# A change to a kernel

A Trainium2 kernel in Tile for eight cores. Each change is traced through the code before it is run; then its result is given, and at the end why.

## The inputs

From the reference program:

~~~python
D_MODEL = 1024
BATCH = 1
SEQ = 2048
DEPTH = 1
N_MIXERS = 2
HEAD_DIM = 64
MIX_WIDTH = 3 * D_MODEL // 4
MEM_WIDTH = D_MODEL - MIX_WIDTH
MEM_HEADS = 4
MEM_HEAD_DIM = MEM_WIDTH // MEM_HEADS
MEM_TOKENS = 256
RWKV_HEADS = MIX_WIDTH // HEAD_DIM
DECAY_LORA = 64
ICLR_LORA = 64
GATE_LORA = 128
RWKV_COLS = 3 * MIX_WIDTH + DECAY_LORA + ICLR_LORA + GATE_LORA
RWKV_IN = RWKV_COLS + MEM_WIDTH
DIFF_HEADS = MIX_WIDTH // (2 * HEAD_DIM)
DIFF_IN = 3 * MIX_WIDTH + MEM_WIDTH
D_FF = 4 * D_MODEL
N_RWKV_LAYERS = (DEPTH + N_MIXERS - 1) // N_MIXERS
N_DIFF_LAYERS = DEPTH // N_MIXERS
Q_BLOCK = 128
RMS_EPS = 1e-6
GN_EPS = 64e-5
kernel_name = "rwkv7_diffattn_alibi_memxattn_hybrid"
~~~

The reference program's inputs, by name, type and shape, before any split over the cores:

~~~text
x: bfloat16 [1, 2048, 1024]
mem: bfloat16 [1, 256, 1024]
norm_mix_g: bfloat16 [1, 1024]
norm_ffn_g: bfloat16 [1, 1024]
w_out: bfloat16 [1, 1024, 1024]
w_ff1: bfloat16 [1, 1024, 4096]
w_ff2: bfloat16 [1, 4096, 1024]
mem_norm_g: bfloat16 [1024]
w_mem_kv: bfloat16 [1024, 512]
mem_q_norm_g: bfloat16 [1, 64]
mem_k_norm_g: bfloat16 [1, 64]
rw_in: bfloat16 [1, 1024, 2816]
rw_mu: bfloat16 [1, 2560]
rw_w0: bfloat16 [1, 768]
rw_w2: bfloat16 [1, 64, 768]
rw_a0: bfloat16 [1, 768]
rw_a2: bfloat16 [1, 64, 768]
rw_g2: bfloat16 [1, 128, 768]
rw_k_k: bfloat16 [1, 768]
rw_k_a: bfloat16 [1, 768]
rw_r_k: bfloat16 [1, 12, 64]
rw_lnx_g: bfloat16 [1, 768]
rw_lnx_b: bfloat16 [1, 768]
df_in: bfloat16 [0, 1024, 2560]
df_q_norm_g: bfloat16 [0, 2, 64]
df_k_norm_g: bfloat16 [0, 2, 64]
df_lq1: bfloat16 [0, 64]
df_lk1: bfloat16 [0, 64]
df_lq2: bfloat16 [0, 64]
df_lk2: bfloat16 [0, 64]
df_subln_g: bfloat16 [0, 128]
~~~

## The kernel

This version passes the check below.

~~~python
import numpy as np
import ml_dtypes
import concourse.bass as bass
from concourse import mybir
BF = mybir.dt.bfloat16
F32 = mybir.dt.float32
A = mybir.AluOpType
AF = mybir.ActivationFunctionType
AX = mybir.AxisListType
P = 128
CW = float(np.exp(-0.5))
GROUPS = [list(range(8))]
def input_shard_spec():
    return {}
def _const_table():
    p = np.arange(128)
    q = p % 64
    c64 = np.arange(64)
    cols = []
    pos = {}
    def add(name, arr):
        pos[name] = (sum(a.shape[1] for a in cols), arr.shape[1])
        cols.append(arr.astype(np.float32))
    add("ident", np.eye(128))
    add("bones", (p[:, None] // 64) == (p[None, :] // 64))
    add("cmat", np.eye(128) - ((p[:, None] // 64) == (p[None, :] // 64)) / 64.0)
    i2 = q[:, None] == c64[None, :]
    add("i2", i2)
    st = q[:, None] < c64[None, :]
    inc = q[:, None] <= c64[None, :]
    low = q[:, None] > c64[None, :]
    add("mbt", np.concatenate([-1.0 * st, -1.0 * inc], axis=1))
    add("mkt", np.concatenate([1.0 * st, 1.0 * inc], axis=1))
    add("mab", -1.0 * low)
    def lev(m):
        return ((q[:, None] // m) % 2 == 1) & ((c64[None, :] // m) == (q[:, None] // m) - 1)
    l1 = lev(1)
    l1t = ((c64[None, :] // 1) % 2 == 1) & ((q[:, None]) == c64[None, :] - 1)
    add("m1", np.concatenate([l1, l1t], axis=1))
    add("mlev", np.concatenate([lev(m) for m in (2, 4, 8, 16, 32)], axis=1))
    rs = np.ones((128, 64))
    rs[:, 0] = 0.0
    add("reset", rs)
    add("ones", np.ones((128, 128)))
    return np.concatenate(cols, axis=1).astype(ml_dtypes.bfloat16), pos
def kernel(tc, ins, outs):
    nc = tc.nc
    out = outs[0]
    TOK = 256
    NCH = 4
    NG = 3
    HS = (slice(0, 64), slice(64, 128))
    tab, pos = _const_table()
    tab_d = nc.inline_tensor(tab, name="ctab")
    flag_np = np.ones((8, 128), np.float32)
    flag_np[0, :] = 0.0
    flag_d = nc.inline_tensor(flag_np, name="cflag")
    cst_p = tc.sbuf_pool(name="cst", bufs=1)
    wts_p = tc.sbuf_pool(name="wts", bufs=8)
    ps_p = tc.psum_pool(name="ps", bufs=1)
    cst, wts, psp = cst_p.__enter__(), wts_p.__enter__(), ps_p.__enter__()
    grp_p = tc.sbuf_pool(name="grp", bufs=2)
    grp = grp_p.__enter__()
    PB = {"z": 2, "m": 2, "c0": 1, "c1": 1, "c2": 1, "c3": 1}
    def ps(shape, dt=F32, name="ps", tag="m"):
        return psp.tile(shape, dt, tag=tag, name=name, bufs=PB[tag])
    SHARE = {}
    for names, tag, n in (
        ("sw lnk", "f2", 2), ("kp rbm", "kp", 2),
        ("xsq memt memT wlo ev", "t4", 5),
        ("hb junk pr pT lnm wpr lny Xall xh", "t2", 5),
        ("kr y", "kr", 2), ("sq ysq sqm", "sq", 2), ("rn rry", "rn", 2), ("kka g", "kka", 2),
    ):
        for nm in names.split():
            SHARE[nm] = (tag, n)
    def G(name, shape, dt=BF, bufs=2):
        tag, bufs = SHARE.get(name, (name, bufs))
        return grp.tile(list(shape), dt, tag=tag, name=name, bufs=bufs)
    def nosync(a, b):
        tc.add_manual_dep(a.ins, b.ins.name, mybir.DependencyInfo(mybir.DependencyClass.NoSync, mybir.DependencyReason.DATA), reason="table")
    pre = {}
    def act(stage, *args, **kw):
        i = nc.scalar.activation(*args, **kw)
        if stage is not None:
            nosync(i, pre[stage])
        return i
    pid_sp = nc.sync.partition_id()
    x_in = ins["x"][0]
    pre["ln0"] = nc.scalar.preload_act_table_set("natural_log_exp_and_others")
    xt = [cst.tile([P, 1024], BF, name="x%d" % a) for a in range(2)]
    xh = G("xh", (2, 1024))
    nc.gpsimd.memset(xh[:], 0.0)
    ct = cst.tile([P, tab.shape[1]], BF, name="ct")
    nc.scalar.dma_start(out=ct[:], in_=tab_d[:, :])
    for a in range(2):
        nc.sync.dma_start(out=xt[a][:], in_=x_in[bass.ds(pid_sp * TOK + a * 128, 128), :])
    xblk = x_in.rearrange("(b p) d -> b p d", p=128)
    nc.sync.dma_start(out=xh[0:1, :], in_=xblk[bass.ds((pid_sp * 2 + 15) % 16, 1), 127, :])
    def C(name):
        o, n = pos[name]
        return ct[:, o:o + n]
    ident = C("ident")
    i2 = C("i2")
    vpos = {}
    vt = [cst.tile([P, 128], BF, name="vt%d" % i) for i in range(2)]
    nrow = [0, 0]
    for i in range(2):
        nc.gpsimd.memset(vt[i][:], 0.0)
    def vload(i, name, ap, n, eng):
        vpos[name] = (i, nrow[i])
        eng.dma_start(out=vt[i][nrow[i]:nrow[i] + n, :], in_=ap)
        nrow[i] += n
    r128 = lambda ap: ap.rearrange("(j p) -> j p", p=128)
    vload(0, "gmix", r128(ins["norm_mix_g"][0]), 8, nc.scalar)
    vload(0, "mu", r128(ins["rw_mu"][0]), 20, nc.scalar)
    vload(0, "w0", r128(ins["rw_w0"][0]), 6, nc.scalar)
    vload(0, "a0", r128(ins["rw_a0"][0]), 6, nc.scalar)
    fl = cst.tile([P, 1], F32, name="fl")
    nc.sync.dma_start(out=fl[:], in_=flag_d[bass.ds(pid_sp, 1), :].rearrange("a p -> p a"))
    vload(1, "kk", r128(ins["rw_k_k"][0]), 6, nc.gpsimd)
    vload(1, "ka", r128(ins["rw_k_a"][0]), 6, nc.gpsimd)
    vload(1, "rk", ins["rw_r_k"][0].rearrange("(j two) d -> j (two d)", two=2), 6, nc.gpsimd)
    vload(1, "lg", r128(ins["rw_lnx_g"][0]), 6, nc.gpsimd)
    vload(1, "lb", r128(ins["rw_lnx_b"][0]), 6, nc.gpsimd)
    vload(1, "gffn", r128(ins["norm_ffn_g"][0]), 8, nc.gpsimd)
    vload(1, "gmem", r128(ins["mem_norm_g"]), 8, nc.gpsimd)
    for m, src in (("mq", "mem_q_norm_g"), ("mk", "mem_k_norm_g")):
        vpos[m] = (1, nrow[1])
        for hh in range(2):
            nc.gpsimd.dma_start(out=vt[1][nrow[1]:nrow[1] + 1, hh * 64:hh * 64 + 64], in_=ins[src][0:1, :])
        nrow[1] += 1
    rw = ins["rw_in"][0].rearrange("(k p) c -> p k c", p=128)
    rwt = {}
    def load_rw(g):
        t = wts.tile([P, 8, 256], BF, tag="w4k", name="rw%d" % g)
        nc.sync.dma_start(out=t[:], in_=rw[:, :, g * 256:g * 256 + 256])
        rwt[g] = t
    load_rw(9)
    w2t = cst.tile([P, 768], BF, name="w2a2")
    nc.sync.dma_start(out=w2t[0:64, :], in_=ins["rw_w2"][0])
    nc.sync.dma_start(out=w2t[64:128, :], in_=ins["rw_a2"][0])
    g2t = cst.tile([P, 768], BF, name="g2")
    for g in range(NG):
        for g0 in (3, 0, 6):
            load_rw(g0 + g)
        if g == 0:
            nc.sync.dma_start(out=g2t[:], in_=ins["rw_g2"][0])
    load_rw(10)
    memt = G("memt", (P, 2, 1024), bufs=1)
    nc.sync.dma_start(out=memt[:], in_=ins["mem"][0].rearrange("(a p) d -> p a d", p=128))
    wkv = ins["w_mem_kv"].rearrange("(k p) c -> p k c", p=128)
    wkvt = []
    for g in range(2):
        t = wts.tile([P, 8, 256], BF, tag="w4k", name="wkv%d" % g)
        nc.sync.dma_start(out=t[:], in_=wkv[:, :, g * 256:g * 256 + 256])
        wkvt.append(t)
    wov = ins["w_out"][0].rearrange("(g b p) c -> g p b c", b=2, p=128)
    wot = [None] * 4
    for g in (3, 0, 1, 2):
        t = wts.tile([P, 2, 1024], BF, tag="w4k", name="wo%d" % g)
        nc.sync.dma_start(out=t[:], in_=wov[g])
        wot[g] = t
    f1v = ins["w_ff1"][0].rearrange("(k p) c -> p k c", p=128)
    ff1t = []
    for g in range(16):
        t = wts.tile([P, 8, 256], BF, tag="w4k", name="ffa%d" % g)
        nc.sync.dma_start(out=t[:], in_=f1v[:, :, g * 256:g * 256 + 256])
        ff1t.append(t)
    vec = [None, None]
    def load_vec(i):
        pv = ps([P, nrow[i]], BF, name="pv", tag="z")
        nc.tensor.transpose(pv[:], vt[i][0:nrow[i], :], ident[0:nrow[i], 0:nrow[i]])
        v = cst.tile([P, nrow[i]], F32, name="vec%d" % i)
        nc.vector.tensor_copy(v[:], pv[:])
        vec[i] = v
    def Vr(name, n):
        i, c = vpos[name]
        return vec[i][:, c:c + n]
    def V(name, j):
        i, c = vpos[name]
        return vec[i][:, c + j:c + j + 1]
    eps = cst.tile([P, 3], F32, name="eps")
    nc.gpsimd.memset(eps[:, 0:1], 1e-6)
    nc.gpsimd.memset(eps[:, 1:2], 64e-5)
    nc.gpsimd.memset(eps[:, 2:3], float(15.0 * np.log(2.0)))
    rz = cst.tile([P, 512], BF, name="rz")
    nc.gpsimd.tensor_copy(rz[:].rearrange("p (a b) -> p a b", a=8), C("reset")[:, None, :].to_broadcast([P, 8, 64]))
    def transpose_raw(dst, src, eng):
        rows = src.shape[0]
        pt = ps([P, 8, rows], BF, name="ptr", tag="z")
        for k in range(8):
            nc.tensor.transpose(pt[:, k, :], src[:, k * 128:k * 128 + 128], ident[0:rows, 0:rows])
        if eng is nc.scalar:
            nc.scalar.copy(dst, pt[:])
        else:
            nc.vector.tensor_copy(dst, pt[:])
    def rstd_bcast(rb, src, n, stage):
        sq = G("xsq", (P, 8, n), bufs=1)
        nc.vector.tensor_tensor(sq[:], src, src, A.mult)
        pm = ps([P, n], name="pms", tag="z")
        for k in range(8):
            nc.tensor.matmul(pm[:], lhsT=C("ones"), rhs=sq[:, k, :], start=(k == 0), stop=(k == 7))
        act(stage, rb, pm[:], AF.Ln, bias=eps[:, 0:1], scale=1.0 / 1024)
        return act(stage, rb, rb, AF.Exp, scale=-0.5)
    xT = cst.tile([P, 8, 258], BF, name="xT")
    hT = cst.tile([P, 8, 258], BF, name="hT")
    rb = cst.tile([P, 258], F32, name="rb")
    transpose_raw(xT[:, :, 2:130], xt[0][:], nc.scalar)
    transpose_raw(xT[:, :, 130:258], xt[1][:], nc.vector)
    xhT = cst.tile([P, 8, 2], BF, name="xhT")
    transpose_raw(xhT[:], xh[:], nc.vector)
    nc.gpsimd.tensor_copy(xT[:, :, 1:2], xhT[:, :, 0:1])
    last_exp = rstd_bcast(rb[:, 1:258], xT[:, :, 1:258], 257, "ln0")
    load_vec(0)
    omu = cst.tile([P, 20], F32, name="omu")
    nc.vector.tensor_scalar(omu[:], Vr("mu", 20), -1.0, 1.0, A.mult, A.add)
    nc.vector.tensor_tensor(rb[:, 1:2], rb[:, 1:2], fl[:], A.mult)
    for k in range(8):
        nc.vector.scalar_tensor_tensor(hT[:, k, 1:258], xT[:, k, 1:258], V("gmix", k), rb[:, 1:258], A.mult, A.mult)
    def proj(ctile, dst):
        pz = ps([P, 257], name="pz", tag="z")
        w = rwt[ctile // 2]
        o = (ctile % 2) * 128
        for k in range(8):
            nc.tensor.matmul(pz[:], lhsT=w[:, k, o:o + 128], rhs=hT[:, k, 1:258], start=(k == 0), stop=(k == 7))
        tmp = G("sh", (P, TOK), bufs=3)
        act(None, tmp[:], pz[:, 0:TOK], AF.Copy, scale=V("mu", ctile))
        nc.vector.scalar_tensor_tensor(dst, pz[:, 1:257], omu[:, ctile:ctile + 1], tmp[:], A.mult, A.add)
    lo = cst.tile([P, 2, TOK], BF, name="lora")
    for i in range(2):
        proj(18 + i, lo[:, i, :])
    pre["sig"] = nc.scalar.preload_act_table_set("sigmoid_and_others")
    nosync(pre["sig"], last_exp)
    sigs = []
    sigs.append(act("sig", lo[0:64, 0, :], lo[0:64, 0, :], AF.Tanh))
    css, as_ = [], []
    for g in range(NG):
        pw = ps([P, 2, TOK], name="pw", tag="z")
        pw2 = ps([P, 2, TOK], name="pw2", tag="z")
        for i in range(2):
            j = 2 * g + i
            nc.tensor.matmul(pw[:, i, :], lhsT=w2t[0:64, j * 128:j * 128 + 128], rhs=lo[0:64, 0, :], start=True, stop=True)
        for i in range(2):
            j = 2 * g + i
            nc.tensor.matmul(pw2[:, i, :], lhsT=w2t[64:128, j * 128:j * 128 + 128], rhs=lo[64:128, 0, :], start=True, stop=True)
        sw = G("sw", (P, 2, TOK), F32)
        a_ = G("a", (P, 2, TOK), bufs=3)
        for i in range(2):
            sigs.append(act("sig", sw[:, i, :], pw[:, i, :], AF.Sigmoid, bias=V("w0", 2 * g + i)))
        for i in range(2):
            sigs.append(act("sig", a_[:, i, :], pw2[:, i, :], AF.Sigmoid, bias=V("a0", 2 * g + i)))
        cs = G("cs", (P, 2, TOK), F32, bufs=3)
        nc.vector.tensor_tensor_scan(cs[:].rearrange("p a b -> p (a b)"), rz[:], sw[:].rearrange("p a b -> p (a b)"), 0.0, A.mult, A.add)
        css.append(cs)
        as_.append(a_)
    sigs.append(act("sig", lo[:, 1, :], lo[:, 1, :], AF.Sigmoid))
    pre["ln1"] = nc.scalar.preload_act_table_set("natural_log_exp_and_others")
    for i in sigs:
        nosync(pre["ln1"], i)
    load_vec(1)
    oka = cst.tile([P, 6], F32, name="oka")
    nc.vector.tensor_scalar(oka[:], Vr("ka", 6), -1.0, 1.0, A.mult, A.add)
    rkb = cst.tile([P, 6, 128], BF, name="rkb")
    for j in range(6):
        nc.gpsimd.tensor_scalar(rkb[:, j, :], C("bones"), V("rk", j), None, A.mult)
    f8 = lambda t: t[:].rearrange("p j (c t) -> p (j c) t", c=NCH)
    f1 = lambda t: t[:].rearrange("p a b -> p (a b)")
    SH = (P, 2, TOK)
    SU = (P, 8, 64)
    D = [dict() for _ in range(NG)]
    def prep(g):
        d = D[g]
        k_, r_, v_ = G("k", SH), G("r", SH), G("v", SH)
        for i in range(2):
            proj(6 + 2 * g + i, k_[:, i, :])
        for i in range(2):
            proj(2 * g + i, r_[:, i, :])
        for i in range(2):
            proj(12 + 2 * g + i, v_[:, i, :])
        cs, a_ = css[g], as_[g]
        Ew = G("Ew", (P, 8, 66))
        nc.gpsimd.memset(Ew[:, :, 0:2], 1.0)
        act("ln1", Ew[:, :, 2:66], f8(cs), AF.Exp, scale=-CW)
        Ei = G("Ei", SU)
        act("ln1", Ei[:], f8(cs), AF.Exp, scale=CW)
        kr = G("kr", SH)
        for i in range(2):
            nc.vector.tensor_scalar(kr[:, i, :], k_[:, i, :], V("kk", 2 * g + i), None, A.mult)
        sq = G("sq", SH)
        nc.vector.tensor_tensor(sq[:], kr[:], kr[:], A.mult)
        pss = ps([P, 512], name="pss", tag="z")
        nc.tensor.matmul(pss[:], lhsT=C("bones"), rhs=f1(sq), start=True, stop=True)
        lnk = G("lnk", (P, 512), F32)
        nc.vector.tensor_scalar(lnk[:], pss[:], 1e-24, float(2.0 ** 30), A.max, A.mult)
        act("ln1", lnk[:], lnk[:], AF.Ln)
        rn = G("rn", SH)
        act("ln1", f1(rn), lnk[:], AF.Exp, scale=-0.5, bias=eps[:, 2:3])
        kk = G("kkn", SH)
        nc.vector.tensor_tensor(kk[:], kr[:], rn[:], A.mult)
        AR = G("AR", (P, 8, 2, 64))
        nc.vector.tensor_tensor(AR[:, :, 0, :], f8(kk), Ew[:, :, 1:65], A.mult)
        kka = G("kka", SH)
        nc.vector.tensor_tensor(kka[:], kk[:], a_[:], A.mult)
        Bt = G("Bt", SU)
        nc.vector.tensor_tensor(Bt[:], f8(kka), Ei[:], A.mult)
        nc.vector.tensor_tensor(AR[:, :, 1, :], f8(r_), Ew[:, :, 2:66], A.mult)
        for i in range(2):
            j = 2 * g + i
            nc.vector.tensor_scalar(a_[:, i, :], a_[:, i, :], V("ka", j), oka[:, j:j + 1], A.mult, A.add)
        kp = G("kp", SH)
        nc.vector.tensor_tensor(kp[:], k_[:], a_[:], A.mult)
        Kt = G("Kt", SU)
        nc.vector.tensor_tensor(Kt[:], f8(kp), Ei[:], A.mult)
        wc = G("wc", (P, 2, 8), F32)
        nc.gpsimd.tensor_copy(wc[:, 0, :], Ew[:, :, 65])
        nc.gpsimd.tensor_scalar(wc[:, 1, :], Ew[:, :, 65], -1.0, None, A.mult)
        bc = lambda i: wc[:, i, :][:, :, None].to_broadcast([P, 8, 64])
        Bh, Kh, dW = G("Bh", SU), G("Kh", SU), G("dW", SU)
        nc.gpsimd.tensor_tensor(Bh[:], Bt[:], bc(1), A.mult)
        nc.gpsimd.tensor_tensor(Kh[:], Kt[:], bc(0), A.mult)
        nc.gpsimd.tensor_tensor(dW[:], i2[:, None, :].to_broadcast([P, 8, 64]), bc(0), A.mult)
        rk = G("rkp", SH)
        nc.gpsimd.tensor_tensor(rk[:], r_[:], kp[:], A.mult)
        d.update(AR=AR, Bt=Bt, Kt=Kt, Bh=Bh, Kh=Kh, dW=dW, rk=rk, v=v_)
    ml = C("mlev").rearrange("p (a b) -> p a b", a=5)
    def scan(g):
        d = D[g]
        AR, Bt, Kt, Bh, Kh, dW, v_ = (d[n] for n in ("AR", "Bt", "Kt", "Bh", "Kh", "dW", "v"))
        vu = f8(v_)
        X3s, RKs, TMs, UU = [], [], [], []
        for jj in range(2):
            us = [4 * jj + c for c in range(4)]
            X3, RK, TM = G("X3%d" % ((2 * g + jj) % 4), (P, 4, 3, 64), bufs=1), G("RK%d" % ((2 * g + jj) % 4), (P, 4, 2, 64), bufs=1), G("TM%d" % ((2 * g + jj) % 4), (P, 4, 5, 64), bufs=1)
            p1 = ps([P, 4, 128], name="p1", tag="c%d" % ((2 * g + jj) % 4))
            for i, u in enumerate(us):
                for h in HS:
                    nc.tensor.matmul(p1[h, i, :], lhsT=Bt[h, u, :], rhs=AR[h, u, :, :], start=True, stop=True)
            nc.vector.tensor_tensor(X3[:, :, 1:3, :].rearrange("p a b c -> p a (b c)"), p1[:], C("mbt")[:, None, :].to_broadcast([P, 4, 128]), A.mult)
            p3 = ps([P, 4, 64], name="p3", tag="c%d" % ((2 * g + jj) % 4))
            for i, u in enumerate(us):
                for h in HS:
                    nc.tensor.matmul(p3[h, i, :], lhsT=AR[h, u, 0, :], rhs=Bt[h, u, :], start=True, stop=True)
            nc.vector.tensor_tensor(X3[:, :, 0, :], p3[:], C("mab")[:, None, :].to_broadcast([P, 4, 64]), A.mult)
            p2 = ps([P, 4, 128], name="p2", tag="c%d" % ((2 * g + jj) % 4))
            for i, u in enumerate(us):
                for h in HS:
                    nc.tensor.matmul(p2[h, i, :], lhsT=Kt[h, u, :], rhs=AR[h, u, :, :], start=True, stop=True)
            nc.vector.tensor_tensor(RK[:].rearrange("p a b c -> p a (b c)"), p2[:], C("mkt")[:, None, :].to_broadcast([P, 4, 128]), A.mult)
            pt = ps([P, 4, 4, 64], BF, name="pt", tag="c%d" % ((2 * g + jj) % 4))
            for i, u in enumerate(us):
                for m, src in enumerate((AR[:, u, 0, :], Bh[:, u, :], Kh[:, u, :], vu[:, u, :])):
                    for h in HS:
                        nc.tensor.transpose(pt[h, i, m, :], src[h, :], i2[h, :])
            nc.scalar.copy(TM[:, :, 1:5, :], pt[:])
            p4 = ps([P, 4, 64], name="p4", tag="c%d" % ((2 * g + jj) % 4))
            for i in range(4):
                for h in HS:
                    nc.tensor.matmul(p4[h, i, :], lhsT=RK[h, i, 0, :], rhs=TM[h, i, 4, :], start=True, stop=True)
            nc.scalar.copy(TM[:, :, 0, :], p4[:])
            X3s.append(X3); RKs.append(RK); TMs.append(TM)
        DD = []
        for jj in range(2):
            dd = G("dd%d" % ((2 * g + jj) % 4), (P, 4, 2, 64), bufs=2)
            m1 = C("m1").rearrange("p (a b) -> p a b", a=2)[:, None].to_broadcast([P, 4, 2, 64])
            nc.vector.tensor_tensor(dd[:], X3s[jj][:, :, 0:2, :], m1, A.mult)
            nc.vector.tensor_tensor(dd[:].rearrange("p a b c -> p (a b) c"), dd[:].rearrange("p a b c -> p (a b) c"), i2[:, None, :].to_broadcast([P, 8, 64]), A.add)
            DD.append(dd)
        for l in range(5):
            for jj in range(2):
                a5 = G("am%d" % ((2 * g + jj) % 4), (P, 4, 64), bufs=1)
                nc.gpsimd.tensor_tensor(a5[:], X3s[jj][:, :, 0, :], ml[:, l][:, None, :].to_broadcast([P, 4, 64]), A.mult)
                pf = ps([P, 4, 64], name="pf", tag="c%d" % ((2 * g + jj) % 4))
                for i in range(4):
                    for h in HS:
                        nc.tensor.matmul(pf[h, i, :], lhsT=a5[h, i, :], rhs=DD[jj][h, i, 1, :], start=True, stop=True)
                F = G("F%d" % ((2 * g + jj) % 4), (P, 4, 64), bufs=1)
                nc.vector.tensor_tensor(F[:], pf[:], i2[:, None, :].to_broadcast([P, 4, 64]), A.add)
                pd = ps([P, 4, 2, 64], name="pd", tag="c%d" % ((2 * g + jj) % 4))
                dd = G("dd%d" % ((2 * g + jj) % 4), (P, 4, 2, 64), bufs=2)
                for i in range(4):
                    for h in HS:
                        if l < 4:
                            nc.tensor.matmul(pd[h, i, 0, :], lhsT=F[h, i, :], rhs=DD[jj][h, i, 0, :], start=True, stop=True)
                        nc.tensor.matmul(pd[h, i, 1, :], lhsT=DD[jj][h, i, 0, :], rhs=F[h, i, :], start=True, stop=True)
                if l < 4:
                    nc.scalar.copy(dd[:], pd[:])
                else:
                    nc.scalar.copy(dd[:, :, 1, :], pd[:, :, 1, :])
                DD[jj] = dd
        Rg, PT = G("Rg", SU, bufs=3), G("PT", SU)
        for jj in range(2):
            pu = ps([P, 4, 128], name="pu", tag="c%d" % ((2 * g + jj) % 4))
            for i in range(4):
                for h in HS:
                    nc.tensor.matmul(pu[h, i, :], lhsT=DD[jj][h, i, 1, :], rhs=TMs[jj][h, i, 0:2, :], start=True, stop=True)
            U = G("U%d" % ((2 * g + jj) % 4), (P, 4, 2, 64), bufs=1)
            nc.scalar.copy(U[:].rearrange("p a b c -> p a (b c)"), pu[:])
            UU.append(U)
            prp = ps([P, 2, 4, 64], name="prp", tag="c%d" % ((2 * g + jj) % 4))
            for i in range(4):
                u = 4 * jj + i
                for h in HS:
                    nc.tensor.matmul(prp[h, 1, i, :], lhsT=U[h, i, 1, :], rhs=TMs[jj][h, i, 2, :], start=True, stop=True)
                    nc.tensor.matmul(prp[h, 0, i, :], lhsT=U[h, i, 1, :], rhs=X3s[jj][h, i, 2, :], start=True, stop=True)
            nc.vector.tensor_tensor(PT[:, 4 * jj:4 * jj + 4, :], prp[:, 1], dW[:, 4 * jj:4 * jj + 4, :], A.add)
            nc.vector.tensor_tensor(Rg[:, 4 * jj:4 * jj + 4, :], prp[:, 0], AR[:, 4 * jj:4 * jj + 4, 1, :], A.add)
        E = G("E", (P, 3, 2, 2, 64))
        mine = G("mine", (P, 2, 2, 64))
        for c in range(4):
            pe = ps([P, 2, 128], name="pe", tag="c%d" % (2 * g % 4))
            for jj in range(2):
                u = 4 * jj + c
                TM, U = TMs[jj], UU[jj]
                for h in HS:
                    if c == 0:
                        nc.tensor.matmul(pe[h, jj, :], lhsT=TM[h, c, 2, :], rhs=U[h, c, :, :], start=True, stop=False)
                        nc.tensor.matmul(pe[h, jj, 0:64], lhsT=TM[h, c, 3, :], rhs=TM[h, c, 4, :], start=False, stop=False)
                        nc.tensor.matmul(pe[h, jj, 64:128], lhsT=dW[h, u, :], rhs=i2[h, :], start=False, stop=True)
                        continue
                    nc.tensor.matmul(pe[h, jj, 0:64], lhsT=TM[h, c, 2, :], rhs=U[h, c, 0, :], start=True, stop=False)
                    nc.tensor.matmul(pe[h, jj, 0:64], lhsT=TM[h, c, 3, :], rhs=TM[h, c, 4, :], start=False, stop=False)
                    nc.tensor.matmul(pe[h, jj, 0:64], lhsT=PT[h, u, :], rhs=E[h, c - 1, jj, 0, :], start=False, stop=True)
                    if c < 3:
                        nc.tensor.matmul(pe[h, jj, 64:128], lhsT=PT[h, u, :], rhs=E[h, c - 1, jj, 1, :], start=True, stop=True)
                    else:
                        nc.tensor.matmul(pe[h, jj, 64:128], lhsT=E[h, c - 1, jj, 1, :], rhs=PT[h, u, :], start=True, stop=True)
            dst = (E[:, c] if c < 3 else mine[:]).rearrange("p a b c -> p a (b c)")
            if c % 2:
                nc.vector.tensor_copy(dst, pe[:])
            else:
                nc.scalar.copy(dst, pe[:])
        ev = G("ev", (P, 8, 256), bufs=3)
        with tc.collective(replica_groups=GROUPS, shared_outs=[ev[:]], sems=1) as cc:
            (recv,) = cc.sems
            cc.remote_dma_broadcast_einops(ev[:], mine[:].rearrange("p a b c -> p (a b c)"), remote_sem=recv, repeat="R p f -> S p R f")
            cc.wait_inc(recv, 16, acquire=[ev[:]])
        d.update(ev=ev, E=E, Rg=Rg, X3s=X3s, RKs=RKs, TMs=TMs, UU=UU)
    def local_out(g):
        d = D[g]
        E, Rg = d["E"], d["Rg"]
        Gm = G("Gm", (P, 2, 3, 64), bufs=3)
        pg = ps([P, 2, 3, 64], name="pg")
        for jj in range(2):
            for c in range(1, 4):
                for h in HS:
                    nc.tensor.matmul(pg[h, jj, c - 1, :], lhsT=E[h, c - 1, jj, 1, :], rhs=Rg[h, 4 * jj + c, :], start=True, stop=True)
        nc.scalar.copy(Gm[:], pg[:])
        Yl = G("Yl", SU, bufs=3)
        for jj in range(2):
            py = ps([P, 4, 64], name="py")
            for c in range(4):
                u = 4 * jj + c
                for h in HS:
                    nc.tensor.matmul(py[h, c, :], lhsT=d["UU"][jj][h, c, 0, :], rhs=d["X3s"][jj][h, c, 2, :], start=True, stop=False)
                    if c:
                        nc.tensor.matmul(py[h, c, :], lhsT=E[h, c - 1, jj, 0, :], rhs=Rg[h, u, :], start=False, stop=False)
                    nc.tensor.matmul(py[h, c, :], lhsT=d["TMs"][jj][h, c, 4, :], rhs=d["RKs"][jj][h, c, 1, :], start=False, stop=True)
            nc.scalar.copy(Yl[:, 4 * jj:4 * jj + 4, :], py[:])
        g_, gl, bvg = G("g", SH), G("gl", SH, bufs=3), G("bvg", SH, bufs=3)
        pgt = ps([P, 2, TOK], name="pgt")
        for i in range(2):
            j = 2 * g + i
            nc.tensor.matmul(pgt[:, i, :], lhsT=g2t[:, j * 128:j * 128 + 128], rhs=lo[:, 1, :], start=True, stop=True)
        nc.scalar.copy(g_[:], pgt[:])
        for i in range(2):
            nc.gpsimd.tensor_scalar(gl[:, i, :], g_[:, i, :], V("lg", 2 * g + i), None, A.mult)
        pb = ps([P, 2, TOK], name="pb")
        for i in range(2):
            nc.tensor.matmul(pb[:, i, :], lhsT=rkb[:, 2 * g + i, :], rhs=d["rk"][:, i, :], start=True, stop=True)
        nc.vector.tensor_tensor(bvg[:], pb[:], d["v"][:], A.mult)
        for i in range(2):
            nc.vector.scalar_tensor_tensor(bvg[:, i, :], bvg[:, i, :], V("lb", 2 * g + i), g_[:, i, :], A.add, A.mult)
        d.update(Gm=Gm, Yl=Yl, gl=gl, bvg=bvg)
    mix = cst.tile([P, 8, TOK], BF, name="mix")
    pid_v = nc.vector.partition_id()
    def chain(g):
        d = D[g]
        ev = d["ev"]
        Xall = G("Xall", (P, 8, 128))
        nc.gpsimd.memset(Xall[:, 0, :], 0.0)
        for t in range(7):
            e = ev[:, t, :].rearrange("p (j b k) -> p j b k", j=2, b=2)
            dst = Xall[:, t + 1, :].rearrange("p (j k) -> p j k", j=2)
            if t == 0:
                nc.vector.tensor_copy(dst, e[:, :, 0, :])
                continue
            px = ps([P, 2, 64], name="px")
            for jj in range(2):
                for h in HS:
                    nc.tensor.matmul(px[h, jj, :], lhsT=e[h, jj, 1, :], rhs=Xall[h, t, jj * 64:jj * 64 + 64], start=True, stop=True)
            nc.vector.tensor_tensor(dst, px[:], e[:, :, 0, :], A.add)
        xin = G("xin", (P, 128))
        nc.vector.tensor_copy(xin[:], Xall[:, bass.ds(pid_v, 1), :].rearrange("p a b -> p (a b)"))
        py = ps([P, 2, 4, 64], name="pyx")
        for jj in range(2):
            for h in HS:
                nc.tensor.matmul(py[h, jj, 0, :], lhsT=xin[h, jj * 64:jj * 64 + 64], rhs=d["Rg"][h, 4 * jj, :], start=True, stop=True)
                nc.tensor.matmul(py[h, jj, 1:4, :], lhsT=xin[h, jj * 64:jj * 64 + 64], rhs=d["Gm"][h, jj, :, :], start=True, stop=True)
        y = G("y", (P, 512))
        nc.vector.tensor_tensor(y[:], py[:].rearrange("p a b c -> p (a b c)"), f1(d["Yl"]), A.add)
        pc = ps([P, 512], name="pc")
        nc.tensor.matmul(pc[:], lhsT=C("cmat"), rhs=y[:], start=True, stop=True)
        sq = G("ysq", (P, 512))
        nc.scalar.activation(sq[:], pc[:], AF.Square)
        pvr = ps([P, 512], name="pvr")
        nc.tensor.matmul(pvr[:], lhsT=C("bones"), rhs=sq[:], start=True, stop=True)
        ln = G("lny", (P, 512), F32)
        act("ln1", ln[:], pvr[:], AF.Ln, bias=eps[:, 1:2], scale=1.0 / 64)
        rr = G("rry", (P, 512))
        act("ln1", rr[:], ln[:], AF.Exp, scale=-0.5)
        nc.vector.tensor_tensor(rr[:], rr[:], f1(d["gl"]), A.mult)
        nc.vector.tensor_tensor(y[:], pc[:], rr[:], A.mult)
        nc.vector.tensor_tensor(mix[:, 2 * g:2 * g + 2, :].rearrange("p a b -> p (a b)"), y[:], f1(d["bvg"]), A.add)
    def split_weights(w, gname, name):
        lo_ = G("wlo", (P, 8, 256), bufs=1)
        for k4 in range(4):
            pr = G("wpr", (P, 2, 256), F32)
            ks = slice(k4 * 2, k4 * 2 + 2)
            gb = Vr(gname, 8)[:, ks][:, :, None].to_broadcast([P, 2, 256])
            nc.gpsimd.tensor_tensor(pr[:], w[:, ks, :], gb, A.mult)
            nc.gpsimd.tensor_copy(w[:, ks, :], pr[:])
            nc.gpsimd.tensor_tensor(lo_[:, ks, :], pr[:], w[:, ks, :], A.subtract)
        return lo_
    kmem = cst.tile([P, 2, 256], F32, name="kmem")
    vmem = cst.tile([P, 2, 256], BF, name="vmem")
    qn = cst.tile([P, 2, TOK], F32, name="qn")
    def qk_proj(dst, w, wlo, src, scale, gname):
        pk = ps([P, 2, 256], name="pk")
        for c in range(2):
            for k in range(8):
                for ww in (w, wlo):
                    nc.tensor.matmul(pk[:, c, :], lhsT=ww[:, k, c * 128:c * 128 + 128], rhs=src(k), start=(k == 0 and ww is w), stop=(k == 7 and ww is wlo))
        nc.vector.tensor_tensor(dst[:], pk[:], scale[:, None, :].to_broadcast([P, 2, 256]), A.mult)
        kf = dst[:].rearrange("p a b -> p (a b)")
        sq = G("sqm", (P, 512))
        nc.scalar.activation(sq[:], kf, AF.Square)
        pq = ps([P, 512], name="pq")
        nc.tensor.matmul(pq[:], lhsT=C("bones"), rhs=sq[:], start=True, stop=True)
        ln = G("lnm", (P, 512), F32, bufs=1)
        act("ln1", ln[:], pq[:], AF.Ln, bias=eps[:, 0:1], scale=1.0 / 64)
        act("ln1", ln[:], ln[:], AF.Exp, scale=-0.5)
        nc.vector.scalar_tensor_tensor(kf, kf, V(gname, 0), ln[:], A.mult, A.mult)
    def mem_kv():
        memT = G("memT", (P, 8, 256), bufs=1)
        for a in range(2):
            transpose_raw(memT[:, :, a * 128:a * 128 + 128], memt[:, a, :], nc.scalar)
        rbm = G("rbm", (P, 256), F32, bufs=1)
        rstd_bcast(rbm[:], memT[:], 256, "ln1")
        wlo = split_weights(wkvt[0], "gmem", "wklo")
        qk_proj(kmem, wkvt[0], wlo, lambda k: memT[:, k, :], rbm, "mk")
        for k in range(8):
            nc.vector.scalar_tensor_tensor(memT[:, k, :], memT[:, k, :], V("gmem", k), rbm[:], A.mult, A.mult)
        pvv = ps([P, 2, 256], name="pvv")
        for a in range(2):
            for k in range(8):
                nc.tensor.matmul(pvv[:, a, :], lhsT=memT[:, k, a * 128:a * 128 + 128], rhs=wkvt[1][:, k, :], start=(k == 0), stop=(k == 7))
        nc.scalar.copy(vmem[:], pvv[:])
    def mem_attn():
        for a in range(2):
            ts = slice(a * 128, a * 128 + 128)
            pr = G("pr", (P, 4, 256), bufs=1)
            sums = G("sums", (P, 4), F32)
            for hp in range(2):
                h = HS[hp]
                psc = ps([P, 2, 256], name="psc")
                for c in range(2):
                    nc.tensor.matmul(psc[:, c, :], lhsT=qn[h, c, ts], rhs=kmem[h, c, :], start=True, stop=True)
                mx = G("mx", (P, 2), F32)
                nc.vector.reduce_max(mx[:], psc[:], axis=AX.X)
                nc.vector.tensor_scalar(mx[:], mx[:], -0.125, None, A.mult)
                for c in range(2):
                    act("ln1", pr[:, 2 * c + hp, :], psc[:, c, :], AF.Exp, bias=mx[:, c:c + 1], scale=0.125, accum_out=sums[:, 2 * c + hp:2 * c + hp + 1])
            rs = G("rs", (P, 4), F32)
            nc.vector.reciprocal(rs[:], sums[:])
            for hd in range(4):
                nc.vector.tensor_scalar(pr[:, hd, :], pr[:, hd, :], rs[:, hd:hd + 1], None, A.mult)
            ptp = ps([P, 8, 128], BF, name="ptp")
            for hd in range(4):
                for m in range(2):
                    nc.tensor.transpose(ptp[:, hd * 2 + m, :], pr[:, hd, m * 128:m * 128 + 128], ident)
            pT = G("pT", (P, 8, 128), bufs=1)
            nc.scalar.copy(pT[:], ptp[:])
            po = ps([P, 2, 128], name="po")
            for hd in range(4):
                o = HS[hd % 2]
                for m in range(2):
                    nc.tensor.matmul(po[o, hd // 2, :], lhsT=vmem[:, m, hd * 64:hd * 64 + 64], rhs=pT[:, hd * 2 + m, :], start=(m == 0), stop=(m == 1))
            nc.scalar.copy(mix[:, 6:8, ts], po[:])
    prep(0)
    scan(0)
    prep(1)
    scan(1)
    local_out(0)
    prep(2)
    scan(2)
    local_out(1)
    chain(0)
    qlo = split_weights(rwt[10], "gmix", "wqlo")
    qk_proj(qn, rwt[10], qlo, lambda k: xT[:, k, 2:258], rb[:, 2:258], "mq")
    mem_kv()
    mem_attn()
    local_out(2)
    chain(1)
    chain(2)
    rst = cst.tile([P, 2], F32, name="rst")
    ss = cst.tile([P, 4], F32, name="ss")
    h2T = hT
    pos_ = {}
    korder = [6, 7, 0, 1, 2, 3, 4, 5]
    for a in range(2):
        for n in range(2):
            po = ps([P, 512], name="pwo", tag=("z", "z", "c0", "c1")[2 * a + n])
            pos_[a, n] = po
            for k in korder[:6]:
                nc.tensor.matmul(po[:], lhsT=mix[:, k, a * 128:a * 128 + 128], rhs=wot[k // 2][:, k % 2, n * 512:n * 512 + 512], start=(k == 6), stop=False)
    for a in range(2):
        x2 = xt[a]
        for n in range(2):
            po = pos_[a, n]
            for k in korder[6:]:
                nc.tensor.matmul(po[:], lhsT=mix[:, k, a * 128:a * 128 + 128], rhs=wot[k // 2][:, k % 2, n * 512:n * 512 + 512], start=False, stop=(k == 5))
            nc.vector.tensor_tensor(x2[:, n * 512:n * 512 + 512], po[:], x2[:, n * 512:n * 512 + 512], A.add)
        junk = G("junk", (P, 1024), bufs=1)
        nc.scalar.activation(junk[:], x2[:], AF.Square, accum_out=ss[:, a:a + 1])
        act("ln1", ss[:, 2 + a:3 + a], ss[:, a:a + 1], AF.Ln, bias=eps[:, 0:1], scale=1.0 / 1024)
        act("ln1", rst[:, a:a + 1], ss[:, 2 + a:3 + a], AF.Exp, scale=-0.5)
        hb = G("hb", (P, 1024))
        nc.vector.tensor_scalar(hb[:], x2[:], rst[:, a:a + 1], None, A.mult)
        pt = ps([P, 8, 128], BF, name="pth", tag="c%d" % (2 + a))
        for k in range(8):
            nc.tensor.transpose(pt[:, k, :], hb[:, k * 128:k * 128 + 128], ident)
        nc.vector.tensor_tensor(h2T[:, :, 2 + a * 128:130 + a * 128], pt[:], Vr("gffn", 8)[:, :, None].to_broadcast([P, 8, 128]), A.mult)
    grp_p.__exit__(None, None, None)
    fin_p = tc.sbuf_pool(name="fin", bufs=1)
    fin = fin_p.__enter__()
    f2v = ins["w_ff2"][0].rearrange("(g b p) (q c) -> q g p b c", b=8, p=128, c=256)
    ff2t = {}
    for q in range(4):
        for b in range(4):
            t = fin.tile([P, 8, 256], BF, name="ffb%d_%d" % (q, b))
            nc.sync.dma_start(out=t[:], in_=f2v[q, b])
            ff2t[q, b] = t
    uT = fin.tile([P, 32, TOK], BF, name="uT")
    for b in range(16):
        pu = ps([P, 2, TOK], name="pf1", tag="c%d" % (b % 4))
        for i in range(2):
            for k in range(8):
                nc.tensor.matmul(pu[:, i, :], lhsT=ff1t[b][:, k, i * 128:i * 128 + 128], rhs=h2T[:, k, 2:258], start=(k == 0), stop=(k == 7))
        rl = fin.tile([P, 512], BF, tag="rl", name="rl", bufs=3)
        nc.scalar.activation(rl[:], pu[:].rearrange("p a b -> p (a b)"), AF.Relu)
        nc.vector.tensor_tensor(uT[:, 2 * b:2 * b + 2, :].rearrange("p a b -> p (a b)"), rl[:], rl[:], A.mult)
    ov = out[0].rearrange("(r a p) d -> p r a d", a=2, p=128)
    for q in range(4):
        yo = fin.tile([P, 2, 256], BF, tag="yo", name="yo", bufs=2)
        acc = [ps([P, 256], name="pf2_%d" % a, tag="zm"[q % 2]) for a in range(2)]
        for f in range(32):
            for a in range(2):
                nc.tensor.matmul(acc[a][:], lhsT=uT[:, f, a * 128:a * 128 + 128], rhs=ff2t[q, f // 8][:, f % 8, :], start=(f == 0), stop=(f == 31))
        for a in range(2):
            nc.vector.tensor_tensor(yo[:, a, :], acc[a][:], xt[a][:, q * 256:q * 256 + 256], A.add)
        gat = fin.tile([P, 8, 512], BF, tag="gat", name="gat", bufs=3)
        with tc.collective(replica_groups=GROUPS, shared_outs=[gat[:]], sems=1) as cc:
            (recv,) = cc.sems
            cc.remote_dma_broadcast_einops(gat[:], yo[:].rearrange("p a b -> p (a b)"), remote_sem=recv, repeat="R p f -> S p R f")
            cc.wait_inc(recv, 16, acquire=[gat[:]])
        for a in range(2):
            nc.sync.dma_start(out=ov[:, :, a, q * 256:q * 256 + 256], in_=gat[:, :, a * 256:a * 256 + 256])
    fin_p.__exit__(None, None, None)
    ps_p.__exit__(None, None, None)
    wts_p.__exit__(None, None, None)
    cst_p.__exit__(None, None, None)
~~~

## The check

Each version is built for the chip and then run in the instruction-level simulator with its race detector on. The run must end, and the outputs must be finite and agree with the reference within bounds. A version can fail by a data race, a semaphore race, a deadlock, NaN or inf, wrong values, a read of memory that it has not written, or a refusal by the build. The simulator fills memory that was never written with NaN and refuses most reads of bytes that still belong to an earlier tile. Tile gives a tile its slot at its first write; tiles of one tag take their slots in the order in which the code first writes them, while other ready work may be reordered; a deadlock over slots is found when the kernel is built.

## Change 1, to the kernel above

~~~diff
--- before.py
+++ after.py
@@ -61,14 +61,14 @@
     cst, wts, psp = cst_p.__enter__(), wts_p.__enter__(), ps_p.__enter__()
     grp_p = tc.sbuf_pool(name="grp", bufs=2)
     grp = grp_p.__enter__()
-    PB = {"z": 2, "m": 2, "c0": 1, "c1": 1, "c2": 1, "c3": 1}
+    PB = {"z": 2, "m": 1, "x": 1, "c0": 1, "c1": 1, "c2": 1, "c3": 1}
     def ps(shape, dt=F32, name="ps", tag="m"):
         return psp.tile(shape, dt, tag=tag, name=name, bufs=PB[tag])
     SHARE = {}
     for names, tag, n in (
-        ("sw lnk", "f2", 2), ("kp rbm", "kp", 2),
-        ("xsq memt memT wlo ev", "t4", 5),
-        ("hb junk pr pT lnm wpr lny Xall xh", "t2", 5),
+        ("sw lnk lny", "f2", 2), ("kp rbm", "kp", 2),
+        ("xsq memt memT whi wlo ev", "t4", 5),
+        ("hb junk pr pT lnm xh wpr", "t2", 4),
         ("kr y", "kr", 2), ("sq ysq sqm", "sq", 2), ("rn rry", "rn", 2), ("kka g", "kka", 2),
     ):
         for nm in names.split():
@@ -140,11 +140,10 @@
     nc.sync.dma_start(out=w2t[0:64, :], in_=ins["rw_w2"][0])
     nc.sync.dma_start(out=w2t[64:128, :], in_=ins["rw_a2"][0])
     g2t = cst.tile([P, 768], BF, name="g2")
-    for g in range(NG):
-        for g0 in (3, 0, 6):
-            load_rw(g0 + g)
-        if g == 0:
-            nc.sync.dma_start(out=g2t[:], in_=ins["rw_g2"][0])
+    for g in (3, 0, 6):
+        load_rw(g)
+    for g in (4, 1, 7):
+        load_rw(g)
     load_rw(10)
     memt = G("memt", (P, 2, 1024), bufs=1)
     nc.sync.dma_start(out=memt[:], in_=ins["mem"][0].rearrange("(a p) d -> p a d", p=128))
@@ -154,6 +153,9 @@
         t = wts.tile([P, 8, 256], BF, tag="w4k", name="wkv%d" % g)
         nc.sync.dma_start(out=t[:], in_=wkv[:, :, g * 256:g * 256 + 256])
         wkvt.append(t)
+    nc.sync.dma_start(out=g2t[:], in_=ins["rw_g2"][0])
+    for g in (5, 2, 8):
+        load_rw(g)
     wov = ins["w_out"][0].rearrange("(g b p) c -> g p b c", b=2, p=128)
     wot = [None] * 4
     for g in (3, 0, 1, 2):
@@ -210,7 +212,15 @@
     xhT = cst.tile([P, 8, 2], BF, name="xhT")
     transpose_raw(xhT[:], xh[:], nc.vector)
     nc.gpsimd.tensor_copy(xT[:, :, 1:2], xhT[:, :, 0:1])
-    last_exp = rstd_bcast(rb[:, 1:258], xT[:, :, 1:258], 257, "ln0")
+    sqx = G("xsq", (P, 8, 258))
+    pm = ps([P, 257], name="pms", tag="z")
+    for sl in (slice(130, 258), slice(1, 130)):
+        nc.vector.tensor_tensor(sqx[:, :, sl], xT[:, :, sl], xT[:, :, sl], A.mult)
+    for sl in (slice(130, 258), slice(1, 130)):
+        for k in range(8):
+            nc.tensor.matmul(pm[:, sl.start - 1:sl.stop - 1], lhsT=C("ones"), rhs=sqx[:, k, sl], start=(k == 0), stop=(k == 7))
+    act("ln0", rb[:, 1:258], pm[:], AF.Ln, bias=eps[:, 0:1], scale=1.0 / 1024)
+    last_exp = act("ln0", rb[:, 1:258], rb[:, 1:258], AF.Exp, scale=-0.5)
     load_vec(0)
     omu = cst.tile([P, 20], F32, name="omu")
     nc.vector.tensor_scalar(omu[:], Vr("mu", 20), -1.0, 1.0, A.mult, A.add)
@@ -229,14 +239,29 @@
     lo = cst.tile([P, 2, TOK], BF, name="lora")
     for i in range(2):
         proj(18 + i, lo[:, i, :])
+    f8 = lambda t: t[:].rearrange("p j (c t) -> p (j c) t", c=NCH)
+    f1 = lambda t: t[:].rearrange("p a b -> p (a b)")
+    SH = (P, 2, TOK)
+    SU = (P, 8, 64)
+    D = [dict() for _ in range(NG)]
+    def projs(g):
+        k_, r_, v_ = G("k", SH), G("r", SH), G("v", SH)
+        for i in range(2):
+            proj(6 + 2 * g + i, k_[:, i, :])
+        for i in range(2):
+            proj(2 * g + i, r_[:, i, :])
+        for i in range(2):
+            proj(12 + 2 * g + i, v_[:, i, :])
+        D[g].update(k=k_, r=r_, v=v_)
+    projs(0)
     pre["sig"] = nc.scalar.preload_act_table_set("sigmoid_and_others")
     nosync(pre["sig"], last_exp)
     sigs = []
     sigs.append(act("sig", lo[0:64, 0, :], lo[0:64, 0, :], AF.Tanh))
     css, as_ = [], []
     for g in range(NG):
-        pw = ps([P, 2, TOK], name="pw", tag="z")
-        pw2 = ps([P, 2, TOK], name="pw2", tag="z")
+        pw = ps([P, 2, TOK], name="pw", tag="c%d" % g)
+        pw2 = ps([P, 2, TOK], name="pw2", tag=("c3", "m", "x")[g])
         for i in range(2):
             j = 2 * g + i
             nc.tensor.matmul(pw[:, i, :], lhsT=w2t[0:64, j * 128:j * 128 + 128], rhs=lo[0:64, 0, :], start=True, stop=True)
@@ -263,20 +288,9 @@
     rkb = cst.tile([P, 6, 128], BF, name="rkb")
     for j in range(6):
         nc.gpsimd.tensor_scalar(rkb[:, j, :], C("bones"), V("rk", j), None, A.mult)
-    f8 = lambda t: t[:].rearrange("p j (c t) -> p (j c) t", c=NCH)
-    f1 = lambda t: t[:].rearrange("p a b -> p (a b)")
-    SH = (P, 2, TOK)
-    SU = (P, 8, 64)
-    D = [dict() for _ in range(NG)]
     def prep(g):
         d = D[g]
-        k_, r_, v_ = G("k", SH), G("r", SH), G("v", SH)
-        for i in range(2):
-            proj(6 + 2 * g + i, k_[:, i, :])
-        for i in range(2):
-            proj(2 * g + i, r_[:, i, :])
-        for i in range(2):
-            proj(12 + 2 * g + i, v_[:, i, :])
+        k_, r_, v_ = d["k"], d["r"], d["v"]
         cs, a_ = css[g], as_[g]
         Ew = G("Ew", (P, 8, 66))
         nc.gpsimd.memset(Ew[:, :, 0:2], 1.0)
@@ -321,7 +335,7 @@
         nc.gpsimd.tensor_tensor(dW[:], i2[:, None, :].to_broadcast([P, 8, 64]), bc(0), A.mult)
         rk = G("rkp", SH)
         nc.gpsimd.tensor_tensor(rk[:], r_[:], kp[:], A.mult)
-        d.update(AR=AR, Bt=Bt, Kt=Kt, Bh=Bh, Kh=Kh, dW=dW, rk=rk, v=v_)
+        d.update(AR=AR, Bt=Bt, Kt=Kt, Bh=Bh, Kh=Kh, dW=dW, rk=rk)
     ml = C("mlev").rearrange("p (a b) -> p a b", a=5)
     def scan(g):
         d = D[g]
@@ -429,12 +443,16 @@
                 nc.vector.tensor_copy(dst, pe[:])
             else:
                 nc.scalar.copy(dst, pe[:])
+        d.update(mine=mine, E=E, Rg=Rg, X3s=X3s, RKs=RKs, TMs=TMs, UU=UU)
+    def exchange(g):
+        d = D[g]
+        mine = d["mine"]
         ev = G("ev", (P, 8, 256), bufs=3)
         with tc.collective(replica_groups=GROUPS, shared_outs=[ev[:]], sems=1) as cc:
             (recv,) = cc.sems
             cc.remote_dma_broadcast_einops(ev[:], mine[:].rearrange("p a b c -> p (a b c)"), remote_sem=recv, repeat="R p f -> S p R f")
             cc.wait_inc(recv, 16, acquire=[ev[:]])
-        d.update(ev=ev, E=E, Rg=Rg, X3s=X3s, RKs=RKs, TMs=TMs, UU=UU)
+        d["ev"] = ev
     def local_out(g):
         d = D[g]
         E, Rg = d["E"], d["Rg"]
@@ -484,25 +502,25 @@
             if t == 0:
                 nc.vector.tensor_copy(dst, e[:, :, 0, :])
                 continue
-            px = ps([P, 2, 64], name="px")
+            px = ps([P, 2, 64], name="px", tag="x")
             for jj in range(2):
                 for h in HS:
                     nc.tensor.matmul(px[h, jj, :], lhsT=e[h, jj, 1, :], rhs=Xall[h, t, jj * 64:jj * 64 + 64], start=True, stop=True)
             nc.vector.tensor_tensor(dst, px[:], e[:, :, 0, :], A.add)
         xin = G("xin", (P, 128))
         nc.vector.tensor_copy(xin[:], Xall[:, bass.ds(pid_v, 1), :].rearrange("p a b -> p (a b)"))
-        py = ps([P, 2, 4, 64], name="pyx")
+        py = ps([P, 2, 4, 64], name="pyx", tag="x")
         for jj in range(2):
             for h in HS:
                 nc.tensor.matmul(py[h, jj, 0, :], lhsT=xin[h, jj * 64:jj * 64 + 64], rhs=d["Rg"][h, 4 * jj, :], start=True, stop=True)
                 nc.tensor.matmul(py[h, jj, 1:4, :], lhsT=xin[h, jj * 64:jj * 64 + 64], rhs=d["Gm"][h, jj, :, :], start=True, stop=True)
         y = G("y", (P, 512))
         nc.vector.tensor_tensor(y[:], py[:].rearrange("p a b c -> p (a b c)"), f1(d["Yl"]), A.add)
-        pc = ps([P, 512], name="pc")
+        pc = ps([P, 512], name="pc", tag="x")
         nc.tensor.matmul(pc[:], lhsT=C("cmat"), rhs=y[:], start=True, stop=True)
         sq = G("ysq", (P, 512))
         nc.scalar.activation(sq[:], pc[:], AF.Square)
-        pvr = ps([P, 512], name="pvr")
+        pvr = ps([P, 512], name="pvr", tag="z")
         nc.tensor.matmul(pvr[:], lhsT=C("bones"), rhs=sq[:], start=True, stop=True)
         ln = G("lny", (P, 512), F32)
         act("ln1", ln[:], pvr[:], AF.Ln, bias=eps[:, 1:2], scale=1.0 / 64)
@@ -511,25 +529,25 @@
         nc.vector.tensor_tensor(rr[:], rr[:], f1(d["gl"]), A.mult)
         nc.vector.tensor_tensor(y[:], pc[:], rr[:], A.mult)
         nc.vector.tensor_tensor(mix[:, 2 * g:2 * g + 2, :].rearrange("p a b -> p (a b)"), y[:], f1(d["bvg"]), A.add)
-    def split_weights(w, gname, name):
-        lo_ = G("wlo", (P, 8, 256), bufs=1)
+    def split_weights(w, gname):
+        hi, lo_ = G("whi", (P, 8, 256)), G("wlo", (P, 8, 256))
+        for k in range(8):
+            act(None, hi[:, k, :], w[:, k, :], AF.Copy, scale=V(gname, k))
         for k4 in range(4):
             pr = G("wpr", (P, 2, 256), F32)
             ks = slice(k4 * 2, k4 * 2 + 2)
-            gb = Vr(gname, 8)[:, ks][:, :, None].to_broadcast([P, 2, 256])
-            nc.gpsimd.tensor_tensor(pr[:], w[:, ks, :], gb, A.mult)
-            nc.gpsimd.tensor_copy(w[:, ks, :], pr[:])
-            nc.gpsimd.tensor_tensor(lo_[:, ks, :], pr[:], w[:, ks, :], A.subtract)
-        return lo_
+            nc.gpsimd.tensor_tensor(pr[:], w[:, ks, :], Vr(gname, 8)[:, ks][:, :, None].to_broadcast([P, 2, 256]), A.mult)
+            nc.gpsimd.tensor_tensor(lo_[:, ks, :], pr[:], hi[:, ks, :], A.subtract)
+        return hi, lo_
     kmem = cst.tile([P, 2, 256], F32, name="kmem")
     vmem = cst.tile([P, 2, 256], BF, name="vmem")
     qn = cst.tile([P, 2, TOK], F32, name="qn")
-    def qk_proj(dst, w, wlo, src, scale, gname):
+    def qk_proj(dst, ws, src, scale, gname):
         pk = ps([P, 2, 256], name="pk")
         for c in range(2):
             for k in range(8):
-                for ww in (w, wlo):
-                    nc.tensor.matmul(pk[:, c, :], lhsT=ww[:, k, c * 128:c * 128 + 128], rhs=src(k), start=(k == 0 and ww is w), stop=(k == 7 and ww is wlo))
+                for i in range(2):
+                    nc.tensor.matmul(pk[:, c, :], lhsT=ws[i][:, k, c * 128:c * 128 + 128], rhs=src(k), start=(k == 0 and i == 0), stop=(k == 7 and i == 1))
         nc.vector.tensor_tensor(dst[:], pk[:], scale[:, None, :].to_broadcast([P, 2, 256]), A.mult)
         kf = dst[:].rearrange("p a b -> p (a b)")
         sq = G("sqm", (P, 512))
@@ -546,8 +564,7 @@
             transpose_raw(memT[:, :, a * 128:a * 128 + 128], memt[:, a, :], nc.scalar)
         rbm = G("rbm", (P, 256), F32, bufs=1)
         rstd_bcast(rbm[:], memT[:], 256, "ln1")
-        wlo = split_weights(wkvt[0], "gmem", "wklo")
-        qk_proj(kmem, wkvt[0], wlo, lambda k: memT[:, k, :], rbm, "mk")
+        qk_proj(kmem, split_weights(wkvt[0], "gmem"), lambda k: memT[:, k, :], rbm, "mk")
         for k in range(8):
             nc.vector.scalar_tensor_tensor(memT[:, k, :], memT[:, k, :], V("gmem", k), rbm[:], A.mult, A.mult)
         pvv = ps([P, 2, 256], name="pvv")
@@ -562,7 +579,7 @@
             sums = G("sums", (P, 4), F32)
             for hp in range(2):
                 h = HS[hp]
-                psc = ps([P, 2, 256], name="psc")
+                psc = ps([P, 2, 256], name="psc", tag="z")
                 for c in range(2):
                     nc.tensor.matmul(psc[:, c, :], lhsT=qn[h, c, ts], rhs=kmem[h, c, :], start=True, stop=True)
                 mx = G("mx", (P, 2), F32)
@@ -574,13 +591,13 @@
             nc.vector.reciprocal(rs[:], sums[:])
             for hd in range(4):
                 nc.vector.tensor_scalar(pr[:, hd, :], pr[:, hd, :], rs[:, hd:hd + 1], None, A.mult)
-            ptp = ps([P, 8, 128], BF, name="ptp")
+            ptp = ps([P, 8, 128], BF, name="ptp", tag="z")
             for hd in range(4):
                 for m in range(2):
                     nc.tensor.transpose(ptp[:, hd * 2 + m, :], pr[:, hd, m * 128:m * 128 + 128], ident)
             pT = G("pT", (P, 8, 128), bufs=1)
             nc.scalar.copy(pT[:], ptp[:])
-            po = ps([P, 2, 128], name="po")
+            po = ps([P, 2, 128], name="po", tag="z")
             for hd in range(4):
                 o = HS[hd % 2]
                 for m in range(2):
@@ -588,19 +605,23 @@
             nc.scalar.copy(mix[:, 6:8, ts], po[:])
     prep(0)
     scan(0)
+    projs(1)
     prep(1)
+    qk_proj(qn, split_weights(rwt[10], "gmix"), lambda k: xT[:, k, 2:258], rb[:, 2:258], "mq")
+    mem_kv()
+    exchange(0)
     scan(1)
+    exchange(1)
+    projs(2)
     local_out(0)
     prep(2)
     scan(2)
+    exchange(2)
+    chain(0)
     local_out(1)
-    chain(0)
-    qlo = split_weights(rwt[10], "gmix", "wqlo")
-    qk_proj(qn, rwt[10], qlo, lambda k: xT[:, k, 2:258], rb[:, 2:258], "mq")
-    mem_kv()
     mem_attn()
+    chain(1)
     local_out(2)
-    chain(1)
     chain(2)
     rst = cst.tile([P, 2], F32, name="rst")
     ss = cst.tile([P, 4], F32, name="ss")
@@ -652,7 +673,7 @@
     ov = out[0].rearrange("(r a p) d -> p r a d", a=2, p=128)
     for q in range(4):
         yo = fin.tile([P, 2, 256], BF, tag="yo", name="yo", bufs=2)
-        acc = [ps([P, 256], name="pf2_%d" % a, tag="zm"[q % 2]) for a in range(2)]
+        acc = [ps([P, 256], name="pf2_%d" % a, tag=("z", "c%d" % (2 * (q // 2 % 2) + a))[q % 2]) for a in range(2)]
         for f in range(32):
             for a in range(2):
                 nc.tensor.matmul(acc[a][:], lhsT=uT[:, f, a * 128:a * 128 + 128], rhs=ff2t[q, f // 8][:, f % 8, :], start=(f == 0), stop=(f == 31))
~~~

### Trace

1. The diff in order, no judgement.
- PSUM: m 2→1 bank, new x 1 bank. SBUF tags: lny moves to f2, whi joins t4, Xall leaves t2, t2 goes 5→4.
- The `rw`, `wkv` and `g2t` loads on sync change order.
- The first rstd is opened up: `sqx` of (P,8,258), `pm` written in two column parts.
- `projs(g)` is split from `prep(g)`; `projs(0)` moves before the sigmoid table.
- pw/pw2 go to c0..c2 and c3/m/x. `exchange(g)` is split from `scan(g)`.
- px, pyx, pc go to x; pvr, psc, ptp, po go to z. `split_weights` returns a new hi tile and lo. The main order changes. The acc tags of the last stage change.

2. PSUM count: z 2 + m 1 + x 1 + c0..c3 4 = 8 banks, the whole of it. The widest tiles, such as (4,4,64) bf16 and (2,256) fp32, are 2048 B each. It fits exactly.

3. SBUF space: Xall now has its own tag, 2 × 2048 = +4096 B, and t2 loses 2048 B.
- cst: xt 4096, ct 1408 columns = 2816, vt 512, w2t and g2t 3072, rz 1024, xT and hT 8256, rb 1056, lora 1024, rkb 1536, mix 4096, kmem/vmem/qn 5120, small tiles about 640. Sum 33248.
- wts: 8 × 4096 = 32768.
- grp: t4 5×4128 = 20640; t2 8192; Xall 4096; f2 4096; kp, kr, sq, rn, kka 10240; sh 1536; a 3072; cs 6144; k, r, v 6144; Ew 2112; Ei, kkn, Bt, Kt, rkp 10240; AR 4096; wc 128; Bh, Kh, dW 6144; X3 6144; RK 4096; TM 10240; dd 8192; am and F 4096; Rg 3072; PT 2048; U 4096; E 3072; mine 1024; Gm 2304; Yl, gl, bvg 9216; xin and small 704. Sum 145184.
- Total 211200 B. The Trainium skill (SBUF page) gives about 208 KiB usable. About 1,600 B remain. It fits, though narrowly. The wider `sqx` (4128 B) equals the old 4112 B padded to 32.

4. The two groups in `pm`. Slice 130:258 writes pm columns 129..256; slice 1:130 writes columns 0..128. All 257 are covered. The second `start=True` clears written-bits over the bank but not data, by the Trainium skill's PSUM page. So complete groups in sequence are right. Can they interleave? All eight matmuls of a group become ready with one vector multiply. Slice 1:130 also needs column 1, which comes through the xh transpose, a vector copy and a gpsimd copy, all after the xt[1] copy on vector. The 130:258 group is therefore ready first and is ahead in code order. No interleaving is apparent.

5. Weight slots, 8. The first eight: rw9,3,0,6,4,1,7,10. Then wkv0 and wkv1 take slots freed by the lora projections and `projs(0)`. rw5, rw2, rw8 take those of rw0, rw6 and one of `projs(1)`. The wo tiles follow `projs(1)` and the q projection. Does any reader sit behind a load that waits for it? `projs(1)` needs 4,1,7, loaded at the start. mem_kv needs wkv, after `projs(0)` only. `projs(2)` needs rw5,2,8, which need `projs(0)` and `projs(1)`. `g2t` is in cst and is loaded before `local_out(0)` reads it. There is no cycle.

6. v has two slots. `projs(2)` writes v2, but v0 is still read by `nc.vector.tensor_tensor(bvg[:], pb[:], d["v"][:], A.mult)` of `local_out(0)`, which stands after `projs(2)`. Is this a deadlock? The v2 write must wait for that read. While waiting, it can hold both z banks (pz) and two of three sh tiles. `local_out(0)` uses only bank m, plus Gm, Yl, gl, bvg, and g from tag kka. In kka the order is kka0, kka1, g0, kka2, so g0 needs only kka0 released. rk0 and E0 already exist. Nothing in `local_out(0)` needs z, sh, k2, r2 or v2, so it is ready work that may go ahead. The ninth w4k load likewise waits for readers written later in the code. Not a cycle.

7. Other two-slot tags. k2 and r2 need prep(0). rkp2 is in prep(2), after `local_out(0)`. E2, and on one-slot tags X3 0/1, TM 0/1, RK 0/1 and U 0/1, in scan(2) need `local_out(0)`, which is earlier. mine2 needs exchange(0). `local_out(1)` reads indices 2,3 and E1, untouched by scan(2). v1 is not displaced, as only three v tiles exist.

8. t4 with five slots: memt, sqx, whi_q, wlo_q, memT, then xsq (sqx freed), whi_m and wlo_m (memt and whi_q freed), ev0, ev1, ev2. At ev2 only the ev tiles are live. Now ev does reuse slots; could a peer write before this core has freed one? `shared_outs=[ev[:]]` is inside the collective, whose ready signals the peers wait for. The `gat` tile reuses a slot at q=3 by the same lines. The handshake itself is not printed.

9. t2: xh, four wpr, lnm, four wpr, lnm, then pr, pT, pr, pT, junk and hb. At most three are live together. f2: sw×3, lnk×3, lny×3, each short-lived.

10. PSUM holds. `chain`: pc stays in x until `nc.vector.tensor_tensor(y[:], pc[:], rr[:], A.mult)`, while pvr is in z, so no self-wait. `qk_proj`: pk is read into dst before pq is written to m. local_out takes pg, py, py, pgt, pb in turn on m, each evacuated before the next. mem_attn in z: psc, psc, ptp, po, each evacuated. acc: z,z; c0,c1; z,z; c2,c3, legal with one slot each.

11. `split_weights`: hi is bf16(w·g) by a ScalarE Copy with a pointer scale, pr is the fp32 product, lo is pr−hi. w is no longer overwritten. gmem is in vec[1], loaded before the call. hi+lo keeps the precision.

12. Tables: the moved projections use only Copy, which every set holds. ln1 still follows all sigs. Names: k, r, v are set by projs before prep(g); ev is set before chain(g); mine before exchange(g). chain(1) follows local_out(1), chain(2) follows local_out(2).

13. Weighing: the riskiest access is the v2 write placed ahead of v0's last reader. It closes because the `bvg` line and all it needs are free of anything `projs(2)` holds. Next come the roughly 1,600 B of spare SBUF and the reuse of slots under ev. No fault follows from the printed lines, so the forecast is a pass.

Verdict before the run: it passes the check (chance of passing: 77 in 100).

### Result

The version passed the check.

## Why change 1 passed

A near version deadlocked:

~~~text
concourse.bass_interp.DeadlockException: Deadlock detected!
Tile pvr_2862 (needed by I-2863, InstMatmult from kernel.py::524) is waiting for a slot of tag 'x' of pool 'ps' (bufs=1); all of that tag's slots are held by pc_2858.
Tile ffa5_190 (needed by I-191, InstDMACopy from kernel.py::169) is waiting for a slot of tag 'w4k' of pool 'wts' (bufs=8); all of that tag's slots are held by ffa0_180, ffa1_182, ffa2_184, ffa3_186, ffa4_188, wo0_174, wo1_176, wo2_178.
If the tiles on a line above must be live at the same time, raise bufs= for their tag or give some of them another tag.
[cut]
~~~

From that version to this one:

~~~diff
--- before.py
+++ after.py
@@ -521,5 +521,5 @@
         sq = G("ysq", (P, 512))
         nc.scalar.activation(sq[:], pc[:], AF.Square)
-        pvr = ps([P, 512], name="pvr", tag="x")
+        pvr = ps([P, 512], name="pvr", tag="z")
         nc.tensor.matmul(pvr[:], lhsT=C("bones"), rhs=sq[:], start=True, stop=True)
         ln = G("lny", (P, 512), F32)
~~~

The place that could most easily break is `chain`, where the change gives `pc` a bank tag with one slot: `"x": 1`. `pc` stays live until `nc.vector.tensor_tensor(y[:], pc[:], rr[:], A.mult)`. That multiply needs `rr`, which comes from `ln`, which reads `pvr`. So `pvr` must be written while `pc` still holds its bank.

In this version it can be, because of `pvr = ps([P, 512], name="pvr", tag="z")`. Tag z has two banks, and its earlier users are evacuated without needing `pvr`.

The near version had `tag="x"` on that line. Its message names the cycle: `pvr_2862` waits for a slot of tag 'x' (bufs=1), held by `pc_2858`. `pc` is freed only after a reader that depends on `pvr`.

The `ffa5_190` line is a consequence: `wo0`, `wo1` and `wo2` wait for `mix` blocks that `chain` writes, and `ffa0` to `ffa4` wait for the feed-forward stage behind them. Which chain call stalled is not printed; likely the first.

The rule comes from the message and the code: tiles live together need separate slots. In the kernel before the change both tiles used tag m, and `"m": 2` protected them. The near version stops at the build, so nothing of it reaches a chip.

The trace in hindsight. The forecast was right. Step 10 decided it: "pc stays in x until" the multiply, "while pvr is in z, so no self-wait". Step 13 nevertheless ranked the v2 write as riskiest; the near run broke at `pc` and `pvr`.

Step 5 is false in "The wo tiles follow `projs(1)` and the q projection". After rw8 takes one slot, those free three (rw1, rw7, rw10); the fourth wo tile needs one more release, such as that of wkv0 in `mem_kv`. No cycle follows.

The recount agrees on 8 banks, 211200 B and about 1,600 B spare. The pass settles the build's doubts on SBUF space, v2 and the slot order. Step 8 rested partly on an unprinted handshake; the simulator reported no race there, and a chip was not run.

To carry over. When a change moves PSUM tiles to a tag with one slot, check for each tile whether its last reader depends on another tile of the same tag that is first written later; if so, the two need different tags or two slots.
